# A change to a kernel

A Trainium2 kernel in Tile. Each change is traced through the code before it is run; then its result is given, and at the end why.

## The inputs

From the reference program:

~~~python
D_MODEL = 1024
BATCH = 1
SEQ = 1024
DEPTH = 1
CHUNK = 64
EPS = 1e-6
SSD_EXPAND = 2
SSD_INNER = SSD_EXPAND * D_MODEL
SSD_HEAD_DIM = 64
SSD_HEADS = SSD_INNER // SSD_HEAD_DIM
SSD_GROUPS = 4
SSD_HPG = SSD_HEADS // SSD_GROUPS
SSD_STATE = 128
SSD_CONV = 4
SSD_XBC = SSD_INNER + 2 * SSD_GROUPS * SSD_STATE
SCONV_DIM = D_MODEL
SCONV_K = 3
FFN_HIDDEN = ((8 * D_MODEL + 767) // 768) * 256
IN_SIZES = (SSD_INNER, SSD_XBC, SSD_HEADS, SCONV_DIM, SCONV_DIM, SCONV_DIM, D_MODEL, D_MODEL)
IN_DIM = sum(IN_SIZES)
IN_SPLITS = tuple(int(v) for v in np.cumsum(IN_SIZES)[:-1])
kernel_name = 'hybrid_ssd_shortconv_gated_block'
_drawn_inputs = setup_inputs
def setup_inputs(seed: int = 0) -> dict:
    key = jax.random.key(seed)
    ks = jax.random.split(key, 20)
    f32 = jnp.float32
    def nrm(k, shape, scale):
        return jax.random.normal(k, shape, f32) * scale
    x = jax.random.normal(ks[0], (BATCH, SEQ, D_MODEL), f32)
    dt_init = jnp.exp(jax.random.uniform(ks[5], (DEPTH, SSD_HEADS), f32, np.log(1e-3), np.log(1e-1)))
    dt_bias = dt_init + jnp.log(-jnp.expm1(-dt_init))
    return {
        'x': x,
        'norm_mix_w': 1.0 + nrm(ks[1], (DEPTH, D_MODEL), 0.05),
        'w_in': nrm(ks[2], (DEPTH, D_MODEL, IN_DIM), D_MODEL ** -0.5),
        'ssd_conv_w': nrm(ks[3], (DEPTH, SSD_CONV, SSD_XBC), SSD_CONV ** -0.5),
        'ssd_conv_b': nrm(ks[4], (DEPTH, SSD_XBC), 0.01),
        'dt_bias': dt_bias,
        'a_log': jnp.log(jax.random.uniform(ks[6], (DEPTH, SSD_HEADS), f32, 1.0, 16.0)),
        'd_skip': 1.0 + nrm(ks[7], (DEPTH, SSD_HEADS), 0.1),
        'ssd_norm_w': 1.0 + nrm(ks[8], (DEPTH, SSD_INNER), 0.05),
        'w_ssd_proj': nrm(ks[9], (DEPTH, SSD_INNER, D_MODEL), SSD_INNER ** -0.5),
        'sconv_w': nrm(ks[10], (DEPTH, SCONV_K, SCONV_DIM), SCONV_K ** -0.5),
        'w_sconv_proj': nrm(ks[11], (DEPTH, SCONV_DIM, D_MODEL), SCONV_DIM ** -0.5),
        'w_o': nrm(ks[12], (DEPTH, D_MODEL, D_MODEL), D_MODEL ** -0.5),
        'norm_ffn_w': 1.0 + nrm(ks[13], (DEPTH, D_MODEL), 0.05),
        'w_gate': nrm(ks[14], (DEPTH, D_MODEL, FFN_HIDDEN), D_MODEL ** -0.5),
        'w_up': nrm(ks[15], (DEPTH, D_MODEL, FFN_HIDDEN), D_MODEL ** -0.5),
        'w_down': nrm(ks[16], (DEPTH, FFN_HIDDEN, D_MODEL), FFN_HIDDEN ** -0.5),
        'final_norm_w': 1.0 + nrm(ks[17], (D_MODEL,), 0.05),
    }
def setup_inputs(seed=0):
    import zlib
    import numpy as np
    out = dict(_drawn_inputs(seed))
    spreads = {}
    factors = {'ssd_conv_b': 8.0}
    for name, (base, spread) in spreads.items():
        noise = np.random.default_rng([zlib.crc32(name.encode()), seed]).standard_normal(out[name].shape)
        drawn = base * np.exp(spread * noise) if base else spread * noise
        out[name] = __import__('jax').numpy.asarray(drawn.astype(out[name].dtype))
    for name, factor in factors.items():
        out[name] = (out[name] * factor).astype(out[name].dtype)
    return out
~~~

## The kernel

This version passes the check below. Parts that the changes do not touch are left out, as marked.

~~~python
from contextlib import ExitStack
import concourse.bass as bass
import concourse.tile as tile
from concourse import mybir
from concourse._compat import with_exitstack
from concourse.masks import make_identity, make_upper_triangular
F32 = mybir.dt.float32
F32R = mybir.dt.float32r
AF = mybir.ActivationFunctionType
ALU = mybir.AluOpType
P = 128
S = 1024
D = 1024
KT = D // P
NT = S // P
G = 4
HPG = 8
H = G * HPG
NS = 128
INNER = 2048
XBC0 = INNER
B0 = XBC0 + INNER
# ... lines 23 to 29 left out
FH = 2816
FT = FH // P
EPS = 1e-6
NPAGES = 46
@with_exitstack
def hybrid_block(ctx: ExitStack, tc: tile.TileContext, x, nmw, w_in, cw, cb, dtb, alog, dsk, snw,
                 wssd, scw, wsc, wo, nfw, wg, wu, wd, fnw, out):
    nc = tc.nc
    ET = mybir.EngineType
    ctx.enter_context(tc.manual_schedule(engines={ET.PE, ET.Activation, ET.DVE, ET.Pool, ET.SP}))
    x, w_in, out = x[0], w_in[0], out[0]
    wssd, wsc, wo, wg, wu, wd = wssd[0], wsc[0], wo[0], wg[0], wu[0], wd[0]
    cp = ctx.enter_context(tc.tile_pool(name="cp", bufs=1))
    pp = ctx.enter_context(tc.tile_pool(name="pp", bufs=NPAGES))
    sp = ctx.enter_context(tc.tile_pool(name="sp", bufs=2))
    pj = ctx.enter_context(tc.tile_pool(name="pj", bufs=2, space=bass.MemoryType.PSUM))
    sm = ctx.enter_context(tc.tile_pool(name="sm", bufs=4, space=bass.MemoryType.PSUM))
    dr = ctx.enter_context(tc.tile_pool(name="dr", bufs=1, space=bass.MemoryType.DRAM))
    cnt = [0]
    def nm(s):
        cnt[0] += 1
        return f"{s}_{cnt[0]}"
    def page(s, shape=(P, 1024), dt=F32):
        return pp.tile(list(shape), dt, tag="pg", name=nm(s))
    def bank(s):
        return sm.tile([P, 512], F32, tag="sm", name=nm(s))
    def wide(s):
        return pj.tile([P, 1024], F32, tag="pj", name=nm(s))
    def split(src, s, shape):
        hi = page(s + "h", shape, F32R)
        nc.scalar.activation(hi, src, AF.Copy)
        lo = page(s + "l", shape, F32R)
        nc.vector.tensor_sub(lo, src, hi.bitcast(F32))
        return hi, lo
    def mm3(o, lh, ll, rh, rl, first, last):
        nc.tensor.matmul(o, lh, rh, start=first, stop=False)
        nc.tensor.matmul(o, lh, rl, start=False, stop=False)
        nc.tensor.matmul(o, ll, rh, start=False, stop=last)
    ident = cp.tile([P, P], F32, name="ident")
    make_identity(nc, ident)
    caus = cp.tile([P, P], F32, name="caus")
    make_upper_triangular(nc, caus, val=1.0, diag=True)
    ones = cp.tile([P, 1], F32, name="ones")
    nc.vector.memset(ones, 1.0)
    epst = cp.tile([P, 1], F32, name="epst")
    nc.vector.memset(epst, EPS)
    def rstd_of(ssq, n, s):
        shp = list(ssq.shape)
        v = sp.tile(shp, F32, tag="rv", name=nm(s + "v"))
        nc.vector.tensor_scalar(v, ssq, 1.0 / n, EPS, op0=ALU.mult, op1=ALU.add)
        r = sp.tile(shp, F32, tag="rr", name=nm(s + "r"))
        nc.scalar.activation(r, v, AF.Sqrt)
        nc.vector.reciprocal(r, r)
        q = sp.tile(shp, F32, tag="rq", name=nm(s + "q"))
        nc.vector.tensor_mul(q, r, r)
        nc.vector.tensor_mul(q, q, v)
        nc.vector.tensor_scalar(q, q, -0.5, 1.5, op0=ALU.mult, op1=ALU.add)
        nc.vector.tensor_mul(r, r, q)
        return r
    def rows_sq_on(eng, acc, s):
        src, xn, ssq = acc
        i = len(xn)
        t, r = page(s + "n"), src[i]
        if eng == "v":
            nc.vector.scalar_tensor_tensor(t, r, 1.0, r, op0=ALU.mult, op1=ALU.mult, accum_out=ssq[:, i:i + 1])
        else:
            nc.scalar.activation(t, r, AF.Square, accum_out=ssq[:, i:i + 1])
        xn.append(t)
    def rows_acc(src, s):
        return src, [], sp.tile([P, len(src)], F32, tag="ssq", name=nm(s + "ss"))
    def rows_sq(src, s, engs="aaaa"):
        acc = rows_acc(src, s)
        for e in engs:
            rows_sq_on(e, acc, s)
        return acc
    def rows_scale(src, xn, ssq, act=(), pool=()):
        r = rstd_of(ssq, D, "n")
        for i in range(len(src)):
            if i in pool:
                nc.gpsimd.tensor_scalar(xn[i], src[i], r[:, i:i + 1], 1.0, op0=ALU.mult, op1=ALU.mult)
            elif i in act:
                nc.scalar.activation(xn[i], src[i], AF.Copy, scale=r[:, i:i + 1])
            else:
                nc.vector.tensor_scalar_mul(xn[i], src[i], r[:, i:i + 1])
        return xn
    def to_feature(rows, thi, tlo, half, wcol, nwide=0):
        o = slice(half * 512, half * 512 + 512)
        for k in range(KT):
            if k >= nwide:
                pt = bank("pt")
            else:
                if k % 2 == 0:
                    pw = wide("pt")
                pt = pw[:, (k % 2) * 512:(k % 2) * 512 + 512]
            for i in range(4):
                nc.tensor.transpose(pt[:, i * P:(i + 1) * P], rows[i][:, k * P:(k + 1) * P], ident)
            nc.scalar.activation(thi[k][:, o], pt, AF.Copy, scale=wcol[:, k:k + 1])
            nc.vector.scalar_tensor_tensor(tlo[k][:, o], pt, wcol[:, k:k + 1], thi[k][:, o].bitcast(F32),
                                           op0=ALU.mult, op1=ALU.subtract)
            yield
    class Slab:
        def __init__(self, src, shape, s="w"):
            self.src, self.shape, self.s = src, shape, s
            self.st = self.hl = None
        def load(self):
            if self.st is None:
                self.st = page(self.s + "s", self.shape)
                nc.sync.dma_start(self.st, self.src)
        def split(self):
            if self.hl is None:
                self.load()
                self.hl = split(self.st, self.s, self.shape)
                self.st = None
            return self.hl
    def wslab(w, c0, cols=P, r0=0):
        return Slab(w[r0:r0 + D, c0:c0 + cols].rearrange("(k p) f -> p k f", p=P), (P, KT, cols))
    def wrows(w, r0, n, c0, cols):
        return Slab(w[r0:r0 + n * P, c0:c0 + cols].rearrange("(k p) f -> p k f", p=P), (P, n, cols))
    side = []
    def pump(n=1):
        for _ in range(n):
            while side:
                try:
                    next(side[0])
                    break
                except StopIteration:
                    side.pop(0)
    def drain():
        while side:
            pump()
    LD, LS = 3, 1
    def run(jobs, nxt=()):
        slabs = [j[0] for j in jobs if j[0] is not None] + [j for j in nxt]
        i = -1
        for slab, pe, ev in jobs:
            if slab is None:
                pe()
                continue
            i += 1
            slab.split()
            for k in range(i + 1, min(i + 1 + LS, len(slabs))):
                slabs[k].split()
            for k in range(i + 1, min(i + 1 + LD, len(slabs))):
                slabs[k].load()
            wh, wl = slab.hl
            slab.hl = (None, None)
            ps = pe(wh, wl)
            del wh, wl
            if ev is not None:
                ev(ps)
    def feat_half(ps, wh, wl, act_hi, act_lo, hf, cols=P, ks=range(KT)):
        o = slice(hf * 512, hf * 512 + 512)
        for k in ks:
            mm3(ps[:cols, o], wh[:, k, :], wl[:, k, :], act_hi[k][:, o], act_lo[k][:, o], k == 0, k == KT - 1)
    def feat_pe(act_hi, act_lo):
        def f(wh, wl):
            ps = wide("pr")
            for hf in range(2):
                feat_half(ps, wh, wl, act_hi, act_lo, hf)
                pump()
            return ps
        return f
    def every(gen):
        for _ in gen:
            pass
    def first_two(ja, jb, act_hi, act_lo, cols_a, rows_late, wcol, ready, early=0):
        wa = ja[0].split()
        pa = wide("pr")
        feat_half(pa, *wa, act_hi, act_lo, 0, cols_a)
        wb = jb[0].split()
        rows = ready()
        pb = wide("pr")
        feat_half(pb, *wb, act_hi, act_lo, 0, ks=range(early))
        tf = to_feature(rows, act_hi, act_lo, 1, wcol)
        for k in range(KT):
            next(tf)
            if k >= KT - 4:
                kb = range(early + (k - KT + 4) * (KT - early) // 4, early + (k - KT + 5) * (KT - early) // 4)
                feat_half(pb, *wb, act_hi, act_lo, 0, ks=kb)
        every(tf)
        feat_half(pa, *wa, act_hi, act_lo, 1, cols_a)
        ja[0].hl = None
        for j in rows_late[:2]:
            j[0].load()
        rows_late[0][0].split()
        ja[2](pa)
        feat_half(pb, *wb, act_hi, act_lo, 1)
        jb[0].hl = None
        jb[2](pb)
    xt = [page("x") for _ in range(NT)]
    wdt_s, wb_s = wslab(w_in, DT0, H), wslab(w_in, B0)
    warm = cp.tile([P, 1], F32, name="warm")
# ... lines 222 to 224 left out
    ra = cp.tile([96, P], F32, name="ra")
    nc.sync.dma_start(ra, cw[0].rearrange("k (i p) -> (k i) p", p=P))
    rb = cp.tile([80, P], F32, name="rb")
# ... lines 228 to 236 left out
    d2 = cp.tile([16, 2], F32, name="d2")
    nc.sync.dma_start(d2, dsk.rearrange("o (i j) -> (o i) j", j=2))
    dtbc = cp.tile([H, 1], F32, name="dtbc")
    nc.sync.dma_start(dtbc, dtb.rearrange("o h -> h o"))
    al = cp.tile([H, 1], F32, name="al")
    nc.sync.dma_start(al, alog.rearrange("o h -> h o"))
    rd = cp.tile([16, 2, 64], F32, name="rd")
    cols = cp.tile([P, 192], F32, name="cols")
    cwc = lambda k, i: cols[:, k * 24 + i:k * 24 + i + 1]
    nmc = cols[:, 96:104]
    nfc = cols[:, 104:112]
# ... lines 248 to 251 left out
    ac_d = dr.tile([G, NT, HPG, P], F32, name="ac_d")
    e_d = dr.tile([G, NT, HPG, P], F32, name="e_d")
    y_d = [dr.tile([P, S], F32, name=f"y_d{i}") for i in range(16)]
    v_d = [dr.tile([P, S], F32, name=f"v_d{i}") for i in range(KT)]
    ga_d = [dr.tile([P, S], F32, name=f"ga_d{i}") for i in range(KT)]
    gb_d = [dr.tile([P, S], F32, name=f"gb_d{i}") for i in range(KT)]
    rs_d = [dr.tile([NT, P], F32, name=f"rs_d{i}") for i in range(G)]
    dtt = cp.tile([P, NT, H], F32, name="dtt")
    wdt = cp.tile([P, NT, H], F32, name="wdt")
    nac = cp.tile([P, NT, H], F32, name="nac")
    V = nc.vector
    def time_steps(ps):
        a = cp.tile([H, 1], F32, name="a")
# ... lines 265 to 270 left out
        nc.scalar.activation(e, e, AF.Exp, scale=-1.0)
# ... lines 272 to 275 left out
        nc.gpsimd.memset(ac.rearrange("h (c l) -> h c l", l=P)[:, :, 0:1], 0.0)
        def rest():
            yield
            V.tensor_scalar_add(r, e, 2.0)
# ... lines 280 to 321 left out
    def scan(g, bt, ct, xs, zy):
        hs = slice(g * HPG, (g + 1) * HPG)
        def prep(c):
            ab = page("ab", (P, HPG, P))
            nc.sync.dma_start(ab.rearrange("p h l -> p (h l)"),
                              ac_d[g, c].rearrange("h l -> (h l)").partition_broadcast(P))
            eb = cd = None
            if c > 0:
                eb = sp.tile([P, 4, P], F32, tag="eb", name=nm("eb"))
                for j in range(2):
                    nc.sync.dma_start(eb[64 * j:64 * j + 64, :, :],
                                      e_d[g, c].rearrange("(r j) l -> j r l", j=2)[j].partition_broadcast(64))
            return ab, eb
        def prep2(c, ab):
            cd = None
            if 0 < c < NT - 1:
                cd = sp.tile([P, HPG], F32, tag="cd", name=nm("cd"))
                nc.scalar.activation(cd, ab[:, :, P - 1], AF.Exp)
            for h in range(HPG):
                V.tensor_scalar(ab[:, h, :], ab[:, h, :], nac[:, c, g * HPG + h:g * HPG + h + 1], 0.0,
                                op0=ALU.add, op1=ALU.min)
            nc.scalar.activation(ab, ab, AF.Exp)
            return cd
        state = None
        nxt = prep(0)
        yield
        ncd = prep2(0, nxt[0])
        for c in range(NT):
# ... lines 350 to 364 left out
            if not last:
                V.tensor_mul(xx[:, 1], px3, wdt[:, c, hs].unsqueeze(2).to_broadcast([P, HPG, 64]))
                bh = sp.tile([P, P], F32R, tag="bh", name=nm("bh"))
# ... lines 368 to 372 left out
            cbm = sp.tile([P, P], F32, tag="cbm", name=nm("cbm"))
            V.tensor_mul(cbm, pcb[:, 0:P], caus)
            if not last:
                bl = sp.tile([P, P], F32R, tag="bl", name=nm("bl"))
# ... lines 377 to 379 left out
            if not last:
                ns = sp.tile([P, HPG * 64], F32, tag="st", name=nm("st"))
# ... lines 382 to 386 left out
            t = sp.tile([P, 4, P], F32, tag="t", name=nm("t"))
# ... lines 388 to 401 left out
            if not last:
                if c == 0:
                    nc.scalar.activation(ns, pst, AF.Copy)
                else:
                    V.tensor_add(ns, ns, pst)
                state = ns
# ... lines 408 to 410 left out
            for r in range(4):
                V.scalar_tensor_tensor(t[:, r, :], xs[r][:, cs], dkc(4 * g + r),
                                       t[:, r, :] if c > 0 else pdg[:, r * P:(r + 1) * P],
                                       op0=ALU.mult, op1=ALU.add)
            if not last:
                ncd = prep2(c + 1, nxt[0])
            for r in range(4):
                nc.gpsimd.tensor_mul(zy[r][:, cs], zy[r][:, cs], t[:, r, :])
            yield
        del bt, ct, xs
        yield
        sa = page("sa")
        nc.scalar.activation(sa, zy[0], AF.Square)
        yield
        for r in range(1, 4):
            sb = page("sb")
            nc.scalar.activation(sb, zy[r], AF.Square)
            V.tensor_add(sa, sa, sb)
            del sb
            yield
        yield
        pq = bank("pq")
        for c in range(NT):
            nc.tensor.matmul(pq[:, c:c + 1], sa[:, c * P:(c + 1) * P], ones, start=True, stop=True)
        rs = rstd_of(pq[:, 0:NT], INNER // G, "g")
        yield
        prt = bank("prt")
        nc.tensor.transpose(prt[:NT, :P], rs, ident)
        rst = sp.tile([NT, P], F32, tag="rst", name=nm("rst"))
        nc.scalar.activation(rst, prt[:NT, :P], AF.Copy)
        nc.sync.dma_start(rs_d[g], rst)
        rbc = page("rbc")
        nc.sync.dma_start(rbc, rs_d[g].rearrange("c l -> (c l)").partition_broadcast(P))
        yield
        yield
        for r in range(4):
            V.scalar_tensor_tensor(zy[r], zy[r], snc(4 * g + r), rbc, op0=ALU.mult, op1=ALU.mult)
            nc.sync.dma_start(y_d[4 * g + r], zy[r])
        yield
    def conv_silu(i, out_list):
        def f(ps):
            acc = page("cv")
            nc.scalar.activation(acc, ps, AF.Identity, bias=cbc(i), scale=cwc(3, i))
            for sh in (1, 2, 3):
                V.scalar_tensor_tensor(acc[:, sh:], ps[:, :S - sh], cwc(3 - sh, i), acc[:, sh:],
                                       op0=ALU.mult, op1=ALU.add)
            nc.scalar.activation(acc, acc, AF.Silu)
            out_list.append(acc)
        return f
    def silu_to(out_list):
        def f(ps):
            z = page("z")
            nc.scalar.activation(z, ps, AF.Silu)
            out_list.append(z)
        return f
    def gate_raw(dst):
        def f(ps):
            o = page("gt")
            nc.scalar.activation(o, ps, AF.Copy)
            nc.scalar.dma_start(dst, o)
        return f
    def short_conv(j):
        hold = []
        def f0(ps):
            sc = page("sc")
            nc.scalar.activation(sc, ps, AF.Copy)
            hold.append(sc)
        def f1(ps):
            sc = hold[0]
            V.tensor_mul(sc, ps, sc)
            v = page("v")
            nc.scalar.activation(v, sc, AF.Copy, scale=scc(2, j))
            for sh in (1, 2):
                V.scalar_tensor_tensor(v[:, sh:], sc[:, :S - sh], scc(2 - sh, j), v[:, sh:],
                                       op0=ALU.mult, op1=ALU.add)
            hold[0] = v
        def f2(ps):
            v = hold.pop()
            V.tensor_mul(v, ps, v)
            nc.sync.dma_start(v_d[j], v)
        return f0, f1, f2
    hhi = [page("hh", dt=F32R) for _ in range(KT)]
    hlo = [page("hl", dt=F32R) for _ in range(KT)]
    pe_in = feat_pe(hhi, hlo)
    jobs = [(wdt_s, None, time_steps)]
    filler = []
    for j in range(KT):
        f0, f1, f2 = short_conv(j)
        filler += [(wslab(w_in, SC0 + j * P), pe_in, f0), (wslab(w_in, SX0 + j * P), pe_in, f1),
                   (wslab(w_in, SB0 + j * P), pe_in, f2)]
    for j in range(KT):
        filler += [(wslab(w_in, GA0 + j * P), pe_in, gate_raw(ga_d[j])),
                   (wslab(w_in, GB0 + j * P), pe_in, gate_raw(gb_d[j]))]
    share = [8, 7, 7, 18]
    for g in range(G):
        lst, zs = [], []
        def z_last(ps, g=g, lst=lst, zs=zs):
            silu_to(zs)(ps)
            side.append(scan(g, lst[0], lst[1], lst[2:6], list(zs)))
            if g == G - 1:
                side.append(preload(0, early))
            del lst[:], zs[:]
        cs_ = [B0 + g * P, C0 + g * P] + [XBC0 + (4 * g + r) * P for r in range(4)]
        jobs += [(wb_s if c == B0 else wslab(w_in, c), pe_in, conv_silu((c - XBC0) // P, lst)) for c in cs_]
        zj = [(wslab(w_in, (4 * g + r) * P), pe_in, silu_to(zs) if r < 3 else z_last) for r in range(4)]
        if g == 0:
            for r in range(3):
# ... lines 518 to 523 left out
    def halves(src, q, o, s):
        st = page(s, hs2)
        for i in range(2):
            nc.sync.dma_start(st[:, i, :], src[2 * q + i][:, o])
        return st
    merge = [[], []]
    owed = []
    def settle():
        while owed:
            ms, q = owed.pop()
            ms[q] = split(ms[q], "m", hs2)
    mjobs = [[], []]
    ins = [None, None]
    def merge_jobs(tt):
        o = slice(tt * 512, tt * 512 + 512)
        ms = merge[tt]
        for j in range(KT):
            cur = {}
            def pa(wh, wl, part, cur=cur, j=j):
                if part == 0:
                    cur["ps"] = wide("mg")
                    gt = cur["gt"] = page("gg", hs2)
                    nc.sync.dma_start(gt[:, 0, :], ga_d[j][:, o])
                    nc.sync.dma_start(gt[:, 1, :], gb_d[j][:, o])
                if part == 2:
                    settle()
                    nc.scalar.activation(cur["gt"], cur["gt"], AF.Sigmoid)
                ys, vs = ins[tt]
                ps = cur["ps"]
                for k in range(8):
                    if part < 2:
                        q = part * 4 + k // 2
                        mm3(ps[:, 0:512], wh[:, k, :], wl[:, k, :], ys[q][0][:, k % 2, :], ys[q][1][:, k % 2, :],
                            part == 0 and k == 0, part == 1 and k == 7)
                    else:
                        mm3(ps[:, 512:1024], wh[:, k, :], wl[:, k, :], vs[k // 2][0][:, k % 2, :],
                            vs[k // 2][1][:, k % 2, :], k == 0, k == 7)
                    if k % 4 == 3:
                        pump()
            def ev(_, cur=cur, j=j):
                gt = cur["gt"]
                gf = gt.rearrange("p a l -> p (a l)")
                V.tensor_mul(gf, cur["ps"], gf)
                if j % 2 == 0:
                    ms.append(page("mf", hs2))
                V.tensor_add(ms[-1][:, j % 2, :], gt[:, 0, :], gt[:, 1, :])
                if j % 2 == 1:
                    owed.append((ms, j // 2))
                cur.clear()
                if j == KT - 1:
                    settle()
                    ins[tt] = None
            mjobs[tt] += [(wslab(wssd, j * P), lambda h, l, f=pa: f(h, l, 0), None),
                          (wslab(wsc, j * P), lambda h, l, f=pa: f(h, l, 2), None),
                          (wslab(wssd, j * P, r0=D), lambda h, l, f=pa: f(h, l, 1), ev)]
    merge_jobs(0)
    merge_jobs(1)
    h1 = [None] * NT
    ojobs = [[], []]
    sq1h = {}
    def out_jobs(tt):
        for n in range(2):
            no = slice(n * 512, n * 512 + 512)
            cur = {}
            for q in range(4):
                def pe(wh, wl, q=q, n=n, no=no, cur=cur):
                    if q == 0:
                        cur["pb"] = [bank("po") for _ in range(4)]
                        if n == 0:
                            for i in range(4 * tt, 4 * tt + 4):
                                h1[i] = page("h1")
                                nc.sync.dma_start(h1[i], x[i * P:(i + 1) * P, :])
                    pump()
                    mh, ml = merge[tt][q]
                    for kk in range(2):
                        for i in range(4):
                            io = slice(i * P, (i + 1) * P)
                            mm3(cur["pb"][i], mh[:, kk, io], ml[:, kk, io], wh[:, kk, :], wl[:, kk, :],
                                q == 0 and kk == 0, q == 3 and kk == 1)
                    if n == 1:
                        merge[tt][q] = None
                def ev(_, n=n, no=no, cur=cur):
                    for i in range(4):
                        V.tensor_add(h1[4 * tt + i][:, no], h1[4 * tt + i][:, no], cur["pb"][i])
                    cur.clear()
                    if tt == 1:
                        if n == 0:
                            sq1h["n"] = [page("hn") for _ in range(4)]
                            sq1h["s"] = cp.tile([P, 2, 4], F32, name="ssq1")
                        for i in range(4):
                            t, r, ac = sq1h["n"][i][:, no], h1[4 + i][:, no], sq1h["s"][:, n, i:i + 1]
                            if i % 2:
                                V.scalar_tensor_tensor(t, r, 1.0, r, op0=ALU.mult, op1=ALU.mult, accum_out=ac)
                            else:
                                nc.scalar.activation(t, r, AF.Square, accum_out=ac)
                ojobs[tt].append((wrows(wo, q * 256, 2, n * 512, 512), pe, ev if q == 3 else None))
    out_jobs(0)
    out_jobs(1)
    def preload(tt, parts):
        o = slice(tt * 512, tt * 512 + 512)
        if ins[tt] is None:
            ins[tt] = ([None] * 8, [None] * 4)
        ahead = None
        for p in list(parts) + [None]:
            st = p and halves((y_d, v_d)[p[0]], p[1], o, "yv"[p[0]])
            if ahead is not None:
                (kind, q), t = ahead
                ins[tt][kind][q] = split(t, "yv"[kind], hs2)
                del t
            ahead = p and (p, st)
            del st
            yield
    early = [(0, 0), (0, 1), (0, 2), (0, 3), (1, 0), (1, 1), (1, 2), (1, 3)]
    late = [(0, 4), (0, 5), (0, 6), (0, 7)]
    a0 = rows_sq(xt[0:4], "x", "avav")
    a1 = rows_acc(xt[4:8], "x")
    del xt
    pc = bank("pc")
    nc.tensor.transpose(pc[:, 0:96], ra, ident[:96, :96])
    nc.tensor.transpose(pc[:, 96:176], rb, ident[:80, :80])
    nc.vector.tensor_copy(cols[:, 0:176], pc[:, 0:176])
    r0 = rows_scale(*a0, act=(2,), pool=(3,))
    rows_sq_on("a", a1, "x")
    rows_sq_on("v", a1, "x")
    wdt_s.split()
    tf = to_feature(r0, hhi, hlo, 0, nmc)
    for _ in range(2):
        next(tf)
    rows_sq_on("a", a1, "x")
    rows_sq_on("v", a1, "x")
    for _ in range(4):
        next(tf)
    r1 = rows_scale(*a1, pool=(0, 1, 2))
    every(tf)
    del a0, r0, tf
    nc.vector.tensor_copy(rd, d2.unsqueeze(2).to_broadcast([16, 2, 64]))
    first_two(jobs[0], jobs[1], hhi, hlo, H, jobs[2:5], nmc, lambda: r1, early=3)
    del a1, r1
    pd2 = bank("pd2")
    nc.tensor.transpose(pd2[:, 0:16], rd.rearrange("a b c -> a (b c)"), ident[:16, :16])
    nc.vector.tensor_copy(cols[:, 176:192], pd2[:, 0:16])
    run(jobs[2:], [mjobs[0][i][0] for i in range(3)])
    drain()
    side.append(preload(0, late))
    pump(1)
    run(mjobs[0], [ojobs[0][i][0] for i in range(3)])
    side.append(preload(1, early))
    run(ojobs[0], [mjobs[1][i][0] for i in range(3)])
    drain()
    side.append(preload(1, late))
    pump(1)
    def norm0():
        for _ in range(6):
            yield
        norm0_rows.append(rows_sq(h1[0:4], "h"))
        yield
        norm0_rows[0] = rows_scale(*norm0_rows[0])
        yield
    norm0_rows = []
    side.append(norm0())
    run(mjobs[1], [ojobs[1][i][0] for i in range(3)])
    drain()
    h2hi = [page("gh", dt=F32R) for _ in range(KT)]
    h2lo = [page("gl", dt=F32R) for _ in range(KT)]
    side.append(to_feature(norm0_rows.pop(), h2hi, h2lo, 0, nfc, nwide=KT))
    fb = page("fb")
    nc.sync.dma_start(fb, fnw.partition_broadcast(P))
    fjobs = []
    pe_ff = feat_pe(h2hi, h2lo)
    chunks = [3] * 6 + [4]
    def ffn(chunk_i, f0, cn):
        us, wds, gu = [], [], []
        lastc = f0 + cn == FT
        for f in range(f0, f0 + cn):
            cur = {}
            wds_f = Slab(wd[f * P:(f + 1) * P, :], (P, D), "d")
            def ev_g(ps, cur=cur, wds_f=wds_f):
                wds_f.load()
                cur["sg"] = page("sg")
                nc.scalar.activation(cur["sg"], ps, AF.Silu)
            def ev_u(ps, cur=cur, wds_f=wds_f):
                sg = cur.pop("sg")
                V.tensor_mul(sg, ps, sg)
                if lastc:
                    wds.append(wds_f.split())
                us.append(split(sg, "fu", (P, S)))
                if not lastc:
                    wds.append(wds_f.split())
            gu += [(wslab(wg, f * P), pe_ff, ev_g), (wslab(wu, f * P), pe_ff, ev_u)]
        def finish(i, o, ssq):
            on_act = i == NT - 1
            if on_act:
                hf = page("hf", (P, 512))
                V.tensor_mul(hf, h1[i][:, 512:], fb[:, 512:])
            V.tensor_add(ssq[:, 0:1], ssq[:, 0:1], ssq[:, 1:2])
            r = rstd_of(ssq[:, 0:1], D, "f")
            for n in range(2):
                no = slice(n * 512, n * 512 + 512)
                if on_act and n == 1:
                    nc.scalar.activation(o[:, no], hf, AF.Copy, scale=r)
                else:
                    V.scalar_tensor_tensor(o[:, no], h1[i][:, no], r, fb[:, no], op0=ALU.mult, op1=ALU.mult)
                nc.sync.dma_start(out[i * P:(i + 1) * P, no], o[:, no])
        def pe_d():
            for i in range(NT):
                io = slice(i * P, (i + 1) * P)
                if lastc:
                    o, ssq = page("fo"), sp.tile([P, 2], F32, tag="fss", name=nm("fss"))
                pbs = [bank("pd"), bank("pd")]
                held = cn - 1 if lastc and i == 0 else cn
                for n, kk in [(n, k) for n in range(2) for k in range(held)] + \
                             [(n, k) for n in range(2) for k in range(held, cn)]:
                    no = slice(n * 512, n * 512 + 512)
                    mm3(pbs[n], us[kk][0][:, io], us[kk][1][:, io], wds[kk][0][:, no], wds[kk][1][:, no],
                        kk == 0, kk == cn - 1)
                for n in range(2):
                    no = slice(n * 512, n * 512 + 512)
                    pb = pbs[n]
                    V.tensor_add(h1[i][:, no], h1[i][:, no], pb)
                    if lastc:
                        nc.scalar.activation(o[:, no], h1[i][:, no], AF.Square, accum_out=ssq[:, n:n + 1])
                if lastc:
                    finish(i, o, ssq)
            us.clear()
            wds.clear()
        return gu, (None, pe_d, None)
    f0, prev = 0, None
    for ci, cn in enumerate(chunks):
        gu, dn = ffn(ci, f0, cn)
        fjobs += (gu[:1] + [prev] + gu[1:]) if ci else gu
        prev = dn
        f0 += cn
    fjobs.append(prev)
    def first_slabs():
        for j in fjobs[:2]:
            j[0].split()
            yield
    def late_rows():
        s2 = sq1h["s"]
        V.tensor_add(s2[:, 0, :], s2[:, 0, :], s2[:, 1, :])
        return rows_scale(h1[4:8], sq1h.pop("n"), s2[:, 0, :], act=(3,))
    side.append(first_slabs())
    run(ojobs[1], [fjobs[i][0] for i in range(2)])
    drain()
    first_two(fjobs[0], fjobs[1], h2hi, h2lo, P, fjobs[2:5], nfc, late_rows, early=3)
    run(fjobs[2:])
_INS = ['x', 'norm_mix_w', 'w_in', 'ssd_conv_w', 'ssd_conv_b', 'dt_bias', 'a_log', 'd_skip', 'ssd_norm_w',
        'w_ssd_proj', 'sconv_w', 'w_sconv_proj', 'w_o', 'norm_ffn_w', 'w_gate', 'w_up', 'w_down', 'final_norm_w']
_OUTS = [((1, 1024, 1024), 'float32')]
def kernel(**inputs):
    import numpy as _np
    import concourse.bacc as _bacc
    import concourse.tile as _tile
    from concourse import mybir as _mybir
    from concourse.bass_utils import run_bass_kernel_spmd as _run
    nc = _bacc.Bacc("TRN2", target_bir_lowering=False, num_devices=1)
    arrays, args = {}, []
    for name in _INS:
        a = _np.ascontiguousarray(inputs[name])
        arrays[f"in_{name}_dram"] = a
        args.append(nc.dram_tensor(f"in_{name}_dram", a.shape, _mybir.dt.from_np(a.dtype), kind="ExternalInput").ap())
    for i, (shape, dtype) in enumerate(_OUTS):
        dt = _mybir.dt.from_np(_np.dtype(dtype))
        args.append(nc.dram_tensor(f"out_{i}_dram", shape, dt, kind="ExternalOutput").ap())
    with _tile.TileContext(nc) as tc:
        hybrid_block(tc, *args)
    r = _run(nc, [arrays], core_ids=[0])
    return r.results[0]["out_0_dram"]
~~~

## The check

Each version is built for the chip and then run in the instruction-level simulator with its race detector on. The run must end, and the outputs must be finite and agree with the reference within bounds. A version can fail by a data race, a semaphore race, a deadlock, NaN or inf, wrong values, a read of memory that it has not written, or a refusal by the build. The simulator fills memory that was never written with NaN and refuses most reads of bytes that still belong to an earlier tile. Tile gives a tile its slot at its first write; tiles of one tag take their slots in the order in which the code first writes them, while other ready work may be reordered; a deadlock over slots is found when the kernel is built.

## Change 1, to the kernel above

~~~diff
--- before.py
+++ after.py
@@ -635,6 +635,300 @@
             yield
     early = [(0, 0), (0, 1), (0, 2), (0, 3), (1, 0), (1, 1), (1, 2), (1, 3)]
     late = [(0, 4), (0, 5), (0, 6), (0, 7)]
+    FU = FT // 2
+    HB = (P, 2, 512)
+    h1_d = [dr.tile([P, D], F32, name=f"h1_d{i}") for i in range(NT)]
+    u_d = [dr.tile([P, FU, 512], F32, name=f"u_d{i}") for i in range(7)]
+    U_AT = {"A11": 0, "A12": 1, "A22": 2, "S1": 3, "S2": 4, "S3": 5, "S4": 6}
+    A_OF = {1: "A11", 2: "A12", 3: "S4", 4: "A22", 5: "S1", 6: "S2", 7: "S3"}
+    B_OF = {1: "B11", 2: "B21", 3: "B22", 4: "T4", 5: "T1", 6: "T2", 7: "T3"}
+    ORDER = (1, 2, 6, 5, 7, 3, 4)
+    LAST = (1, 2, 6, 5, 3, 7, 4)
+    def mmc(o, lh, ll, rh, rl, first, last):
+        nc.tensor.matmul(o, lh, rh, start=first, stop=False, skip_group_check=True)
+        nc.tensor.matmul(o, lh, rl, start=False, stop=False, skip_group_check=True)
+        nc.tensor.matmul(o, ll, rh, start=False, stop=last, skip_group_check=True)
+    def ffn_phase(rows0):
+        T = {}
+        def fill(rows, raw, half):
+            for k in range(KT):
+                if k % 2 == 0:
+                    pg = page("br", HB)
+                    raw[k // 4].append(pg)
+                if half:
+                    pt = bank("pt")
+                else:
+                    if k % 2 == 0:
+                        pw = wide("pt")
+                    pt = pw[:, (k % 2) * 512:(k % 2) * 512 + 512]
+                for i in range(4):
+                    nc.tensor.transpose(pt[:, i * P:(i + 1) * P], rows[i][:, k * P:(k + 1) * P], ident)
+                if k % 2 == 0:
+                    nc.scalar.activation(pg[:, k % 2, :], pt, AF.Copy, scale=nfc[:, k:k + 1])
+                else:
+                    V.tensor_scalar_mul(pg[:, k % 2, :], pt, nfc[:, k:k + 1])
+                yield
+        def put(name, pages):
+            T[name] = []
+            for pg in pages:
+                T[name].append(split(pg, "t", HB))
+                yield
+        raw0, raw1 = ([], []), ([], [])
+        def first_half():
+            yield from fill(rows0, raw0, 0)
+            yield from put("B11", raw0[0])
+            yield from put("B21", raw0[1])
+        def second_half(rows):
+            yield from fill(rows, raw1, 1)
+            t1 = [page("t1", HB) for _ in range(2)]
+            for k in range(2):
+                V.tensor_sub(t1[k], raw1[0][k], raw0[0][k])
+            t2 = [page("t2", HB) for _ in range(2)]
+            for k in range(2):
+                V.tensor_sub(t2[k], raw1[1][k], t1[k])
+            raw0[0].clear()
+            yield from put("T2", t2)
+            yield from put("T1", t1)
+            for k in range(2):
+                V.tensor_sub(raw1[0][k], raw1[1][k], raw1[0][k])
+            yield from put("T3", raw1[0])
+            yield from put("B22", raw1[1])
+            for k in range(2):
+                V.tensor_sub(raw0[1][k], raw0[1][k], t2[k])
+            yield from put("T4", raw0[1])
+        def unit(u):
+            raw, opd, cur = {}, {}, {}
+            def load(i, l):
+                t = raw[f"A{i}{l}"] = page("ws", (P, 4, 2, P))
+                f = (u + (i - 1) * FU) * P
+                for j, w in enumerate((wg, wu)):
+                    nc.sync.dma_start(t[:, :, j, :], w[(l - 1) * 512:l * 512, f:f + P].rearrange("(k p) f -> p k f", p=P))
+            def prep(n):
+                if n == 6:
+                    e = raw["S1"] = page("se", (P, 4, 2, P))
+                    V.tensor_add(e, raw["A21"], raw["A22"])
+                    V.tensor_sub(raw["A21"], raw["A11"], raw["A21"])
+                    V.tensor_sub(raw["A11"], e, raw["A11"])
+                    raw["S3"], raw["S2"] = raw.pop("A21"), raw.pop("A11")
+                if n == 3:
+                    raw["S4"] = raw.pop("A12")
+                    V.tensor_sub(raw["S4"], raw["S4"], raw.pop("S2"))
+                opd[n] = split(raw[A_OF[n]], "w", (P, 4, 2, P))
+                if n in (5, 7, 3, 4):
+                    raw.pop(A_OF[n])
+            def pe(n):
+                h, l = opd.pop(n)
+                if n == 1:
+                    cur["b"] = wide("fb")
+                if n in (2, 5):
+                    cur["d"] = [bank("fd") for _ in range(2)]
+                for m in range(2):
+                    o = cur["b"][:, m * 512:m * 512 + 512] if n in (1, 6, 7, 4) else cur["d"][m]
+                    for k in range(4):
+                        th, tl = T[B_OF[n]][k // 2]
+                        mmc(o, h[:, k, m, :], l[:, k, m, :], th[:, k % 2, :], tl[:, k % 2, :],
+                            k == 0 and n in (1, 2, 5), k == 3 and n in (2, 3, 4))
+            def gated(c, out):
+                nc.scalar.activation(c[:, 0, :], c[:, 0, :], AF.Silu)
+                V.tensor_mul(out, c[:, 0, :], c[:, 1, :])
+            def ev(n):
+                b, d = cur.get("b"), cur.get("d")
+                if n == 1:
+                    cur["c11"] = page("c", HB)
+                    nc.scalar.activation(cur["c11"].rearrange("p a l -> p (a l)"), b, AF.Copy)
+                elif n == 2:
+                    cur["ua"], cur["ub"] = page("ua", HB), page("ub", HB)
+                    c = cur.pop("c11")
+                    for m in range(2):
+                        V.tensor_add(c[:, m, :], c[:, m, :], d[m])
+                    gated(c, cur["ua"][:, 0, :])
+                elif n == 6:
+                    cur["c12"] = page("c", HB)
+                    nc.scalar.activation(cur["c12"].rearrange("p a l -> p (a l)"), b, AF.Copy)
+                elif n == 5:
+                    c = cur["c22"] = page("c", HB)
+                    for m in range(2):
+                        nc.scalar.activation(c[:, m, :], d[m], AF.Copy)
+                elif n == 7:
+                    c = cur.pop("c22")
+                    cf = c.rearrange("p a l -> p (a l)")
+                    V.tensor_add(cf, cf, b)
+                    gated(c, cur["ub"][:, 0, :])
+                elif n == 3:
+                    c = cur.pop("c12")
+                    for m in range(2):
+                        V.tensor_add(c[:, m, :], c[:, m, :], d[m])
+                    gated(c, cur["ua"][:, 1, :])
+                else:
+                    g = page("sg", (P, 512))
+                    nc.scalar.activation(g, b[:, 0:512], AF.Silu)
+                    V.tensor_mul(cur["ub"][:, 1, :], b[:, 512:1024], g)
+                    us, ut = page("us", HB), page("ut", HB)
+                    a11, a21, a22, a12 = cur["ua"][:, 0, :], cur["ua"][:, 1, :], cur["ub"][:, 0, :], cur["ub"][:, 1, :]
+                    s1, s2, s3, s4 = us[:, 0, :], us[:, 1, :], ut[:, 0, :], ut[:, 1, :]
+                    nc.gpsimd.tensor_add(s1, a21, a22)
+                    nc.gpsimd.tensor_sub(s2, s1, a11)
+                    nc.gpsimd.tensor_sub(s3, a11, a21)
+                    nc.gpsimd.tensor_sub(s4, a12, s2)
+                    for name, t in (("A11", a11), ("A12", a12), ("A22", a22), ("S1", s1), ("S2", s2), ("S3", s3),
+                                    ("S4", s4)):
+                        nc.sync.dma_start(u_d[U_AT[name]][:, u, :], t)
+                    cur.clear()
+            return [(lambda n=n: prep(n), lambda n=n: pe(n), lambda n=n: ev(n)) for n in ORDER], load
+        units = [unit(u) for u in range(FU)]
+        steps = [s for st, _ in units for s in st]
+        loads = [(u, il) for u in range(FU) for il in ((1, 1), (1, 2), (2, 1), (2, 2))]
+        done = [0]
+        def load_to(n):
+            while done[0] < min(n, len(loads)):
+                u, il = loads[done[0]]
+                units[u][1](*il)
+                done[0] += 1
+        side.append(first_half())
+        def early_weights():
+            for i in range(2):
+                load_to(4 * i + 2)
+                steps[7 * i][0]()
+                yield
+                steps[7 * i + 1][0]()
+                yield
+            load_to(4)
+            yield
+        side.append(early_weights())
+        run(ojobs[1], [])
+        drain()
+        s2 = sq1h["s"]
+        V.tensor_add(s2[:, 0, :], s2[:, 0, :], s2[:, 1, :])
+        rows1 = rows_scale(h1[4:8], sq1h.pop("n"), s2[:, 0, :], act=(3,))
+        for i in range(NT):
+            nc.sync.dma_start(h1_d[i], h1[i])
+            h1[i] = None
+        gen = second_half(rows1)
+        for s in (0, 1, 7):
+            steps[s][1]()
+            steps[s][2]()
+        for _ in range(KT + 4):
+            next(gen, None)
+        steps[8][1]()
+        steps[8][2]()
+        side.append(gen)
+        rest = steps[2:7] + steps[9:]
+        rest[0][0]()
+        for i, (_, pe, ev) in enumerate(rest):
+            pump(3)
+            load_to(8 + (i + 4) * 4 // 7)
+            pe()
+            ev()
+            if i + 1 < len(rest) and i < 1:
+                rest[i + 1][0]()
+            if i + 2 < len(rest):
+                rest[i + 2][0]()
+        drain()
+        fb = page("fb")
+        nc.sync.dma_start(fb, fnw.partition_broadcast(P))
+        for i in range(NT):
+            h1[i] = page("h1")
+            nc.sync.dma_start(h1[i], h1_d[i])
+        stretches = [(0, 4), (4, 4), (8, 3)]
+        def down(u0, nu, order):
+            raw, opd, cur = {}, {}, {}
+            parts = [(k, min(2, nu - k)) for k in range(0, nu, 2)]
+            def load_b(l, j):
+                raw[f"B{l}{j}"] = []
+                for k, n in parts:
+                    t = page("ds", (P, n, 512))
+                    r = ((l - 1) * FU + u0 + k) * P
+                    nc.sync.dma_start(t, wd[r:r + n * P, (j - 1) * 512:j * 512].rearrange("(k p) d -> p k d", p=P))
+                    raw[f"B{l}{j}"].append(t)
+            def load_a(n):
+                raw[A_OF[n]] = []
+                for k, w in parts:
+                    t = page("uo", (P, w, 512))
+                    nc.sync.dma_start(t, u_d[U_AT[A_OF[n]]][:, u0 + k:u0 + k + w, :])
+                    raw[A_OF[n]].append(t)
+            def prep(n):
+                load_a(n)
+                yield
+                for k, w in parts:
+                    i = k // 2
+                    if n == 6:
+                        t1, t2 = page("t1", (P, w, 512)), page("t2", (P, w, 512))
+                        raw.setdefault("T1", []).append(t1)
+                        raw.setdefault("T2", []).append(t2)
+                        V.tensor_sub(t1, raw["B12"][i], raw["B11"][i])
+                        V.tensor_sub(t2, raw["B22"][i], t1)
+                        yield
+                    if n == 7:
+                        V.tensor_sub(raw["B12"][i], raw["B22"][i], raw["B12"][i])
+                        raw.setdefault("T3", []).append(raw["B12"][i])
+                    if n == 4:
+                        V.tensor_sub(raw["B21"][i], raw["B21"][i], raw["T2"][i])
+                        raw.setdefault("T4", []).append(raw["B21"][i])
+                    a = split(raw[A_OF[n]][i], "u", (P, w, 512))
+                    yield
+                    b = split(raw[B_OF[n]][i], "d", (P, w, 512))
+                    opd.setdefault(n, []).append((a, b))
+                    yield
+            def pe(n, m):
+                if n == 1 and m == 0:
+                    cur["b"] = []
+                if n in (2, 5) and m == 0:
+                    cur["d"] = []
+                if n == 1:
+                    if m % 2 == 0:
+                        cur["w"] = wide("db")
+                    cur["b"].append(cur["w"][:, (m % 2) * 512:(m % 2) * 512 + 512])
+                if n in (2, 5):
+                    cur["d"].append(bank("dd"))
+                o = (cur["b"] if n in (1, 6, 7, 4) else cur["d"])[m]
+                mo = slice(m * P, (m + 1) * P)
+                for k in range(nu):
+                    (ah, al), (bh, bl) = opd[n][k // 2]
+                    mmc(o, ah[:, k % 2, mo], al[:, k % 2, mo], bh[:, k % 2, :], bl[:, k % 2, :],
+                        k == 0 and n in (1, 2, 5), k == nu - 1 and n in (2, 3, 4))
+                if m == 3:
+                    opd.pop(n)
+            TO = {1: (0, 0), 2: (0, 0), 6: (0, 1), 5: (1, 1), 7: (1, 1), 3: (0, 1), 4: (1, 0)}
+            def ev(n, m):
+                i, j = TO[n]
+                o = (cur["b"] if n in (1, 6, 7, 4) else cur["d"])[m]
+                r = h1[4 * i + m][:, j * 512:j * 512 + 512]
+                V.tensor_add(r, r, o)
+            return order, load_b, prep, pe, ev
+        dn = [down(u0, nu, ORDER if u0 + nu < FU else LAST) for u0, nu in stretches]
+        seq = [(s, n) for s in range(len(dn)) for n in dn[s][0]]
+        BL = ((1, 1), (2, 1), (1, 2), (2, 2))
+        need = {1: 1, 2: 2, 6: 4}
+        loaded = [0] * len(dn)
+        def loads_for(s, n):
+            while loaded[s] < need.get(n, 0):
+                dn[s][1](*BL[loaded[s]])
+                loaded[s] += 1
+        def prep_of(s, n):
+            loads_for(s, n)
+            yield from dn[s][2](n)
+        def finish(i):
+            o, ssq = page("fo"), sp.tile([P, 2], F32, tag="fss", name=nm("fss"))
+            for n in range(2):
+                no = slice(n * 512, n * 512 + 512)
+                nc.scalar.activation(o[:, no], h1[i][:, no], AF.Square, accum_out=ssq[:, n:n + 1])
+            V.tensor_add(ssq[:, 0:1], ssq[:, 0:1], ssq[:, 1:2])
+            r = rstd_of(ssq[:, 0:1], D, "f")
+            for n in range(2):
+                no = slice(n * 512, n * 512 + 512)
+                V.scalar_tensor_tensor(o[:, no], h1[i][:, no], r, fb[:, no], op0=ALU.mult, op1=ALU.mult)
+                nc.sync.dma_start(out[i * P:(i + 1) * P, no], o[:, no])
+        every(prep_of(*seq[0]))
+        for q, (s, n) in enumerate(seq):
+            nxt = prep_of(*seq[q + 1]) if q + 1 < len(seq) else iter(())
+            for m in range(4):
+                dn[s][3](n, m)
+                dn[s][4](n, m)
+                for _ in range(3):
+                    next(nxt, None)
+                if s == len(dn) - 1 and n in (3, 4):
+                    finish(m if n == 3 else 4 + m)
+            every(nxt)
     a0 = rows_sq(xt[0:4], "x", "avav")
     a1 = rows_acc(xt[4:8], "x")
     del xt
@@ -683,90 +977,7 @@
     side.append(norm0())
     run(mjobs[1], [ojobs[1][i][0] for i in range(3)])
     drain()
-    h2hi = [page("gh", dt=F32R) for _ in range(KT)]
-    h2lo = [page("gl", dt=F32R) for _ in range(KT)]
-    side.append(to_feature(norm0_rows.pop(), h2hi, h2lo, 0, nfc, nwide=KT))
-    fb = page("fb")
-    nc.sync.dma_start(fb, fnw.partition_broadcast(P))
-    fjobs = []
-    pe_ff = feat_pe(h2hi, h2lo)
-    chunks = [3] * 6 + [4]
-    def ffn(chunk_i, f0, cn):
-        us, wds, gu = [], [], []
-        lastc = f0 + cn == FT
-        for f in range(f0, f0 + cn):
-            cur = {}
-            wds_f = Slab(wd[f * P:(f + 1) * P, :], (P, D), "d")
-            def ev_g(ps, cur=cur, wds_f=wds_f):
-                wds_f.load()
-                cur["sg"] = page("sg")
-                nc.scalar.activation(cur["sg"], ps, AF.Silu)
-            def ev_u(ps, cur=cur, wds_f=wds_f):
-                sg = cur.pop("sg")
-                V.tensor_mul(sg, ps, sg)
-                if lastc:
-                    wds.append(wds_f.split())
-                us.append(split(sg, "fu", (P, S)))
-                if not lastc:
-                    wds.append(wds_f.split())
-            gu += [(wslab(wg, f * P), pe_ff, ev_g), (wslab(wu, f * P), pe_ff, ev_u)]
-        def finish(i, o, ssq):
-            on_act = i == NT - 1
-            if on_act:
-                hf = page("hf", (P, 512))
-                V.tensor_mul(hf, h1[i][:, 512:], fb[:, 512:])
-            V.tensor_add(ssq[:, 0:1], ssq[:, 0:1], ssq[:, 1:2])
-            r = rstd_of(ssq[:, 0:1], D, "f")
-            for n in range(2):
-                no = slice(n * 512, n * 512 + 512)
-                if on_act and n == 1:
-                    nc.scalar.activation(o[:, no], hf, AF.Copy, scale=r)
-                else:
-                    V.scalar_tensor_tensor(o[:, no], h1[i][:, no], r, fb[:, no], op0=ALU.mult, op1=ALU.mult)
-                nc.sync.dma_start(out[i * P:(i + 1) * P, no], o[:, no])
-        def pe_d():
-            for i in range(NT):
-                io = slice(i * P, (i + 1) * P)
-                if lastc:
-                    o, ssq = page("fo"), sp.tile([P, 2], F32, tag="fss", name=nm("fss"))
-                pbs = [bank("pd"), bank("pd")]
-                held = cn - 1 if lastc and i == 0 else cn
-                for n, kk in [(n, k) for n in range(2) for k in range(held)] + \
-                             [(n, k) for n in range(2) for k in range(held, cn)]:
-                    no = slice(n * 512, n * 512 + 512)
-                    mm3(pbs[n], us[kk][0][:, io], us[kk][1][:, io], wds[kk][0][:, no], wds[kk][1][:, no],
-                        kk == 0, kk == cn - 1)
-                for n in range(2):
-                    no = slice(n * 512, n * 512 + 512)
-                    pb = pbs[n]
-                    V.tensor_add(h1[i][:, no], h1[i][:, no], pb)
-                    if lastc:
-                        nc.scalar.activation(o[:, no], h1[i][:, no], AF.Square, accum_out=ssq[:, n:n + 1])
-                if lastc:
-                    finish(i, o, ssq)
-            us.clear()
-            wds.clear()
-        return gu, (None, pe_d, None)
-    f0, prev = 0, None
-    for ci, cn in enumerate(chunks):
-        gu, dn = ffn(ci, f0, cn)
-        fjobs += (gu[:1] + [prev] + gu[1:]) if ci else gu
-        prev = dn
-        f0 += cn
-    fjobs.append(prev)
-    def first_slabs():
-        for j in fjobs[:2]:
-            j[0].split()
-            yield
-    def late_rows():
-        s2 = sq1h["s"]
-        V.tensor_add(s2[:, 0, :], s2[:, 0, :], s2[:, 1, :])
-        return rows_scale(h1[4:8], sq1h.pop("n"), s2[:, 0, :], act=(3,))
-    side.append(first_slabs())
-    run(ojobs[1], [fjobs[i][0] for i in range(2)])
-    drain()
-    first_two(fjobs[0], fjobs[1], h2hi, h2lo, P, fjobs[2:5], nfc, late_rows, early=3)
-    run(fjobs[2:])
+    ffn_phase(norm0_rows.pop())
 _INS = ['x', 'norm_mix_w', 'w_in', 'ssd_conv_w', 'ssd_conv_b', 'dt_bias', 'a_log', 'd_skip', 'ssd_norm_w',
         'w_ssd_proj', 'sconv_w', 'w_sconv_proj', 'w_o', 'norm_ffn_w', 'w_gate', 'w_up', 'w_down', 'final_norm_w']
 _OUTS = [((1, 1024, 1024), 'float32')]
~~~

### Trace

1. Hunks in order.
 - Hunk 1a: constants, `h1_d` (8 DRAM tiles), `u_d` (7 of [P,11,512]), name tables, `mmc`.
 - 1b: `fill`/`put`, which build blocks of the normalised activations in tag `pg`, transposing through `pj` or `sm`.
 - 1c: `unit`, seven products per pair of blocks of 128 gate and up columns; `pj` for `b`, `sm` for `d`; results go to `u_d`.
 - 1d: the driver: early weights, spill of `h1`, `rest` loop with `pump(3)`.
 - 1e: `down` over stretches 4, 4, 3, with `finish`.
 - Hunk 2: the old FFN is removed and `ffn_phase(norm0_rows.pop())` is called. Tile inserts the semaphores in both versions.

2. Algebra of the gate/up stage. From `prep`: S1=A21+A22, S2=S1-A11, S3=A11-A21, S4=A12-S2. From `second_half`: T1=B12-B11, T2=B22-T1, T3=B22-B12, T4=B21-T2.
 - T4 has the sign opposite to the usual, so C21 must add M4.
 - `b` starts at n=1 and takes 6, 7, 4: M1, M1+M6=U2, U2+M7=U3, U3+M4=C21.
 - `d` from n=2 is M2, so C11=M1+M2. `d` restarted at n=5 is M5, and n=3 adds M3.
 - `c22`=M5+U3; `c12`=U2+M5+M3. All four blocks are right.

3. Do the in-place subtractions destroy an operand still needed? `V.tensor_sub(raw["A21"], raw["A11"], raw["A21"])` comes after `e` has read A21. A11 is overwritten by S2 after S3 read it; its split for n=1 was made earlier. A12 becomes S4 after the n=2 split. `raw1[0]` becomes T3 after T1 read it; `raw0[1]` becomes T4 after `put("B21")`. Each overwrite follows the last read of the old value.

4. Indices. FU=11, and 11·128=1408 is half of 2816. `load` takes 512 rows and column `(u + (i - 1) * FU) * P`; the last is (10+11)·128=2688, ending at 2816. `fill` puts k in `raw[k // 4]`, two per page, and `pe` reads `T[...][k // 2]` at `k % 2`. Each matmul contracts 128 rows and gives 128 columns and 512 tokens; each `m` fills one bank.

5. PSUM flags. Each `m` is a whole 2 KiB bank. `k == 0 and n in (1, 2, 5)` sets start. In a bank of `b` the only start is n=1, in `d` n=2 or n=5. Nothing else shares the bank while the tile lives, so the Trainium skill's rule that first_mm clears a whole bank does no harm. Reads between products are mid-group; that skill page on PSUM allows a synchronised read there, and Tile orders PE's next write after the read.

6. PSUM slots. `pj` has 2: unit 0's `b` stays to n=4 while unit 1's is begun by `steps[7]`. Would transposes need a third? `second_half` calls `fill(rows, raw1, 1)`, which takes `bank("pt")`; `first_half` uses `wide` and is drained before. Unit 2's `b` comes after unit 0's last read. In `sm`, units 0 and 1 hold at most 2 each; unit 0's second `d` is first written after its first was replaced. Four suffice.

7. Are operands ready? 12 calls of `next(gen, None)` do 8 fill steps, T2 twice, T1 twice. `steps[8]` uses B21. Trip i=0 pumps T3, T3, B22 and runs n=6 on T2. Trip 1 pumps B22, T4, T4 and runs n=5. n=7, 3, 4 follow with all present.
 Loads: early weights fetch 6; trip 0 reaches 10, so unit 1's four are in. For unit u≥2 at its first step the count is 4u+8, so u and u+1 are whole, ahead of `prep(6)`. The last unit is capped by `min`.

8. Pages, 46. T ends at 14 splits of 2 = 28. Trip 0 after pump: T 22, `raw0[1]` 2, t2 2, `raw1[1]` 1, weights 10 plus `se`, split n=6 2, `ua` 2: 42. n=6 frees 2 and adds `c12`, preparing 5 and 7 peaks at 44. Trip 1 peaks at 45 during splits of B22 and T4. Middle unit: 28 plus about 15 or 16, so 44. Every count is by last access, and fits.

9. Do Python references keep pages? `T`, `raw0`, `raw1`, `rows0` and `rows1` stay referenced through `ffn_phase`: 28+6+4+4=42. If release needed the Python object to die, four pages would remain and the build would deadlock. Tile's description generates a release per tile that depends on all its accessors, after tracing, which is last access. The `del` statements in the passing code hint at the other reading. The tight fit of step 8 is consistent with last access, but this remains the open risk.

10. Output of the stage. `ua`: C11 and C12, `ub`: C22 and C21. For down, A_il has i as token half, l as FFN half: a21=C12, a12=C21, as named. GpSimd sums read SBUF pages only, which is legal. All 7 names are stored for u=0..10 before any `load_a`; Tile tracks DRAM tiles, so the loads wait.

11. Down stage. `b` and `d` hold the same sums; `TO` adds M1 and M2 to (0,0), U2 and M5+M3 to (0,1), M5 and U3 to (1,1), U3+M4 to (1,0). Right. `need` loads B11, B21, then all at n=6. `BL` order matches. T3 and T4 overwrite B12 and B21 after their reads. In `LAST`, n=3 precedes 7; `d` is still M5 and B22 is untouched. The 3-block stretch has parts 2 and 1, and k=2 reads part 1 index 0.
 `prep` yields at most 7 times, under 12, and `every(nxt)` finishes it. Pages: 9 for h1 and `fb`, 8 B, 16 splits, 4 T, 2 loads: 39. PSUM: 2 wides and 4 banks, `d` of n=5 following the last read of n=2's.

12. `finish(m)` at n=3 in the last stretch: halves (0,0) and (0,1) are complete. `finish(4 + m)` at n=4: (1,1) closed at n=7, (1,0) now. `h1` is reloaded from `h1_d`, written before `h1[i] = None`.

13. Removed code. `first_two` and `run` are still used for the input stage; `fjobs` has no reader left. `run(ojobs[1], [])` takes an empty list. Low halves are kept in every product, so the extra subtractions cost little precision.

14. Forecast. No wrong block, unwritten read or bank conflict was found. The riskiest new access is the stream of page writes against 46 slots, closed by the last-access count of 45; the references of step 9 are the one way to a deadlock. A pass is expected.

Verdict before the run: it passes the check (chance of passing: 70 in 100).

### Result

The version passed the check. It also gave the right result on a Trainium2 chip.

## Why change 1 passed

A near version deadlocked:

~~~text
DeadlockException: Deadlock detected!
Tile pt_1425_9843 (needed by I-9844, InstMatmult from kernel.py::660) is waiting for a slot of tag 'sm' of pool 'sm' (bufs=4); all of that tag's slots are held by po_1411_9792, po_1412_9793, po_1413_9794, po_1414_9795.
If the tiles on a line above must be live at the same time, raise bufs= for their tag or give some of them another tag.
  line 994, in kernel: with _tile.TileContext(nc) as tc:
~~~

From that version to this one:

~~~diff
--- before.py
+++ after.py
@@ -656,5 +656,10 @@
                     pg = page("br", HB)
                     raw[k // 4].append(pg)
-                pt = bank("pt")
+                if half:
+                    pt = bank("pt")
+                else:
+                    if k % 2 == 0:
+                        pw = wide("pt")
+                    pt = pw[:, (k % 2) * 512:(k % 2) * 512 + 512]
                 for i in range(4):
                     nc.tensor.transpose(pt[:, i * P:(i + 1) * P], rows[i][:, k * P:(k + 1) * P], ident)
~~~

The easiest place to break was `first_half`, which `pump()` inside `out_jobs` advances while `run(ojobs[1], [])` runs. At q == 0 that job makes four `bank("po")` tiles. They take all four slots of `sm` at their first matmuls and are freed only by `ev`, after q == 3.

A transpose pumped at q == 1 is therefore ahead of the matmuls that finish those groups. If it needs a slot of `sm`, PE waits on itself.

The near version had `pt = bank("pt")` for both halves. Its message shows this: a `pt` tile needed by an InstMatmult waits for `sm`, held by four `po` tiles.

Here the first half uses `pw = wide("pt")`. That is tag `pj`, whose two slots the output projection does not use and whose earlier `mg` tiles are already read by their `ev`. The second half keeps `bank("pt")`, but it runs after `drain()`, when the `po` tiles have been read.

The rule comes from the message and the code: under `tc.manual_schedule`, as here, a pumped tile must not need a slot whose release waits on work that stands later on the same engine.

The trace in hindsight. The forecast was right. Step 6 came nearest: it names `wide` for `first_half`, but never sets it against the four `po` banks held during `run(ojobs[1], [])`.

Step 8's "so 44" for a later unit is too low. After unit 0's n=4 the pages are T 28, unit 1's raw blocks 5, unit 2's loads 4, `ua`/`ub` 3, `us`/`ut` 2 and the n=6 split 2, which is 44. The n=5 split makes 46 while the stores are pending: exactly full. Step 14's "last-access count of 45" repeats the error.

Step 14's "the one way to a deadlock" is too narrow: a slot of `sm` needed under the `po` banks was another to rule out, as the near version shows.

Step 9 took last access from Tile's description but left it open; the pass likely settles it.

To carry over. When a generator pumped inside a job allocates PSUM tiles, check its tag against the tiles that the job holds open across the pump, and whether their release waits on work that stands later on the same engine.
